# A change to a kernel

A Trainium2 kernel in Tile. Each change is traced through the code before it is run; then its result is given, and at the end why.

## The inputs

From the reference program:

~~~python
D_MODEL = 1024
BATCH = 1
SEQ = 256
DEPTH = 1
MIX_WIDTH = D_MODEL
HEAD_DIM = 64
SWA_Q_HEADS = 8
SWA_KV_HEADS = 2
SWA_GROUP = SWA_Q_HEADS // SWA_KV_HEADS
WINDOW = 128
BLOCK = 128
DIFF_HEADS = 4
DIFF_VDIM = 2 * HEAD_DIM
Q_BLOCK = 128
SWA_Q_COLS = SWA_Q_HEADS * HEAD_DIM
SWA_KV_COLS = SWA_KV_HEADS * HEAD_DIM
DIFF_QK_COLS = DIFF_HEADS * 2 * HEAD_DIM
DIFF_V_COLS = DIFF_HEADS * DIFF_VDIM
IN_COLS = SWA_Q_COLS + 2 * SWA_KV_COLS + 2 * DIFF_QK_COLS + DIFF_V_COLS
SWA_OUT = SWA_Q_HEADS * HEAD_DIM
DIFF_OUT = DIFF_HEADS * DIFF_VDIM
MEM_LEN = 256
CROSS_HEADS = 4
CROSS_HEAD_DIM = D_MODEL // CROSS_HEADS
D_FF = 4 * D_MODEL
ROPE_THETA = 10000.0
NORM_EPS = 1e-5
DEPTH_2 = 2
D_FF_2 = 2816
N_EVEN = (DEPTH_2 + 1) // 2
N_ODD = DEPTH_2 // 2
N_ADA = 9
EPS = 1e-6
NEG_INF = -1e30
CONV_WIDTH = 512
CONV_GROUPS = 8
CONV_TAPS = 3
MLA_HEADS = 8
MLA_NOPE = 64
MLA_ROPE = 32
MLA_V = 64
Q_LORA = 256
KV_LORA = 128
HY_IN = 3 * CONV_WIDTH + Q_LORA + KV_LORA + MLA_ROPE
def setup_inputs(seed=0):
    out = dict(first_inputs(seed))
    for name, value in second_inputs(seed + 1).items():
        if name != "x":
            out[name + "_2"] = value
    return out
def setup_inputs(seed=0):
    import zlib
    import numpy as np
    out = dict(_drawn_inputs(seed))
    spreads = {}
    factors = {'g_mix': 3.006,
     'sinks': 7.919,
     'lambda_q1': 3.711,
     'lambda_k2': 8.0,
     'g_diff': 4.324,
     'g_cross': 8.0,
     'g_mem': 8.0,
     'g_mlp': 3.185,
     'g_final': 2.747,
     'norm_g_2': 5.022,
     'final_g_2': 8.43,
     'hy_q_norm_2': 60.353,
     'hy_kv_norm_2': 64.0,
     'nsa_cmp_pe_2': 57.976,
     'nsa_gate_b_2': 64.0,
     'nsa_cmp_w1_2': 3.115}
    for name, (base, spread) in spreads.items():
        noise = np.random.default_rng([zlib.crc32(name.encode()), seed]).standard_normal(out[name].shape)
        drawn = base * np.exp(spread * noise) if base else spread * noise
        out[name] = __import__('jax').numpy.asarray(drawn.astype(out[name].dtype))
    for name, factor in factors.items():
        out[name] = (out[name] * factor).astype(out[name].dtype)
    return out
~~~

## The kernel

This version passes the check below. Parts that the changes do not touch are left out, as marked.

~~~python
import math
from collections import deque
from contextlib import ExitStack
import numpy as np
import concourse.bass as bass
import concourse.tile as tile
from concourse import mybir
import concourse._compat as _compat
def _warn_once_fixed(msg, *args, **kwargs):
    pass
_compat.warn_once_per_call_stack = _warn_once_fixed
_compat.log.warn_once_per_call_stack = _warn_once_fixed
F = mybir.dt.float32
R = mybir.dt.float32r
# ... lines 15 to 17 left out
OP = mybir.AluOpType
AX = mybir.AxisListType
P = 128
S = 256
D = 1024
KD = D // P
# ... lines 24 to 29 left out
LEAD = 1
HY = 14
NS = 20
# ... lines 33 to 39 stand in the diff
WARM = 13
ADA_FROM = 24
ADA_TO = 90
def _tiles(w):
    K, M = w.shape
    return w.reshape(K // P, P, M // P, P).transpose(0, 2, 1, 3)
def _units(seq):
    T, _, n = seq.shape
    per = 2048 // n
    assert T % per == 0
    u = seq.reshape(T // per, per, P, n).transpose(0, 2, 1, 3)
    return np.ascontiguousarray(u).reshape(T // per, P, per * n)
def pack_pairs(w):
    t = _tiles(w)
    K, M = t.shape[:2]
# ... lines 55 to 77 left out
def layout(i):
# ... lines 79 to 96 left out
    cv = g("w_ckv")[0][:, D:]
# ... lines 98 to 150 left out
def constants():
# ... lines 152 to 164 left out
    kz = np.zeros((P, 32))
# ... lines 166 to 180 left out
    join = lambda xs: np.ascontiguousarray(np.concatenate([x.astype(np.float32) for x in xs], 1))
# ... lines 182 to 184 left out
        self.at, o = {}, 0
# ... lines 186 to 223 left out
class Kernel:
    def __init__(self, tc, ctx, dram, out):
        self.tc, self.nc, self.dram, self.out = tc, tc.nc, dram, out
        pool = lambda n, b, **k: ctx.enter_context(tc.tile_pool(name=n, bufs=b, **k))
        self.const = pool("const", 1)
        self.work = pool("work", 2)
        self.gp = pool("gp", GP)
        self.rawp = pool("rawp", RAW_BUFS)
# ... lines 232 to 240 stand in the diff
        return self.work.tile(shape or [P, S], dt, name=name, tag="t", bufs=9)
    def c(self, name, shape, dt=F):
        return self.const.tile(shape, dt, name=name, tag=name)
    def ps(self, name, shape, tag, bufs=2, dt=F):
        return self.psum.tile(shape, dt, name=name, tag=tag, bufs=bufs)
    def otile(self):
        return self.ps("o", [P, S], "O")
    def act(self, out, in_, func=AF.Copy, **k):
        if func in (AF.Exp, AF.Silu, AF.Sqrt, AF.Sin):
            self.now = func
        return self.nc.scalar.activation(out, in_, func, **k)
# ... lines 252 to 261 left out
    def scaled(self, n, out, in_, scale):
        if n:
# ... lines 264 to 281 stand in the diff
            if s.unit is not None and s.unit not in self.index:
                self.index[s.unit] = len(entries)
                entries.append([(nreg + LEAD, 0) if s.raw else (nreg, 1), s.unit, s.raw, []])
                nreg += not s.raw
            if s.sub is not None:
                e = self.index[s.unit]
                self.subs.append((e, len(entries[e][3])))
                entries[e][3].append(s.sub)
        self.order = sorted(range(len(entries)), key=lambda e: entries[e][0])
# ... lines 291 to 309 left out
    def pump(self, must, ahead=SPLIT_AHEAD):
        while self.next_split <= must + ahead and self.next_split < len(self.subs):
# ... lines 312 to 317 left out
            hi = self.hp.tile([P, 1024], R, name="whi", tag="whi")
            lo = self.hp.tile([P, 1024], R, name="wlo", tag="wlo")
# ... lines 320 to 338 left out
    def run(self, steps):
        self.stream_init(steps)
        s_i = -1
        for s in steps:
# ... lines 343 to 350 left out
            elif s.sub is not None:
# ... lines 352 to 357 left out
                s.fn(*self.parts.pop(s_i))
                if s.lazy:
                    self.pump(s_i, SPLIT_AHEAD + 1 - s.lazy)
            else:
# ... lines 362 to 368 stand in the diff
        def done(pr, ps, behind=True):
            if st is not None and "rbs" not in st:
                st.setdefault("wait", []).append(lambda: done(pr, ps))
            elif pr == head - 1 and behind:
                st["behind"] = lambda: done(pr, ps, False)
            elif pr < head:
                t = [self.g("un") for _ in range(2)]
                b = [self.w("unb", [P, 1], bufs=4) for _ in range(2)]
                for m in range(2):
                    self.nc.vector.tensor_reduce(b[m], ps[m][:, S:S + 2], AX.X, OP.add)
                    self.nc.vector.tensor_tensor(t[m], ps[m][:, :S], st["rbs"], OP.mult)
                    if not biased:
                        self.act(t[m], t[m], AF.Identity, bias=b[m])
                if biased:
                    biased(pr, t, b)
                else:
                    evac(pr, Two(*t))
            else:
                evac(pr, ps)
        for s0 in range(0, total, sub_tiles):
            def fn(hi, lo, s0=s0):
                for t in range(s0, min(s0 + sub_tiles, total)):
                    pr, r = divmod(t, 2 * kc)
# ... lines 392 to 411 stand in the diff
            steps.append(Step(fn, (name, unit0 + u), (o, o + min(sub_tiles, total - s0) * P)))
        return steps
    def singles(self, name, x, kc, evac, early=False):
        steps, state = [], {}
        order = early_order(kc, KD) if early else [(m, k) for m in range(KD) for k in range(kc)]
        for s0 in range(0, KD * kc, 8):
            def fn(hi, lo, s0=s0):
                for t in range(s0, s0 + 8):
                    m, k = order[t]
                    if k == 0:
                        if early and m < KD // 2:
                            if m % 2 == 0:
# ... lines 424 to 434 stand in the diff
            steps.append(Step(fn, (name, u), (o, o + 1024)))
        for n, s in enumerate(steps[-2:]):
            s.lazy, s.quiet = n + 1, True
        return steps
    def rowsteps(self, name, x, width, evac, unit0=0, nk=8, kk=4, sub_k=2, tags=("mm", "mm")):
        steps, state = [], {}
        for k0 in range(0, nk, sub_k):
            def fn(hi, lo, k0=k0):
                if k0 == 0:
                    state["ps"] = [self.ps("mm", [P, 512], t) for t in tags]
                last = k0 + sub_k == nk
                ks = range(k0, k0 + sub_k)
# ... lines 447 to 454 stand in the diff
            steps.append(Step(fn, (name, unit0 + u), (r * width, (r + sub_k) * width)))
        return steps
    def norm_part(self, st, c, n, xc, gain, dst=None):
# ... lines 458 to 464 stand in the diff
            if i == n - 1 or "first" in st:
                self.flush()
        if c in st.get("keep", ()):
            st["xg", c] = self.g("xg")
            nc.gpsimd.tensor_scalar(st["xg", c], xc, gain(c), None, op0=OP.mult)
        gains = st.get("two")
        for key in ("", "2") if gains else ("",):
            sq = self.t("sq")
            if key:
                self.act(sq, xc, AF.Square, scale=gains(c))
            elif st.get("first") and c % 2:
                nc.vector.tensor_mul(sq, xc, xc)
            else:
                self.act(sq, xc, AF.Square)
            if i == n - 1:
                st["last" + key] = sq
            elif i == 0:
# ... lines 482 to 490 left out
    def norm_sum(self, st, width, eps, tag="O", table=None):
        nc = self.nc
        two = "two" in st
        ps = self.ps("ssum", [P, 4], tag)
# ... lines 495 to 521 left out
    def along(self, out, by):
        for tb in range(2):
            self.mm(out[:, tb * P:tb * P + P], by[:, tb:tb + 1].to_broadcast([P, P]), self.eye)
    def norm_bc(self, st, scale=1.0):
        rb = self.ps("rb", [P, S], "S")
        self.along(rb, st["by"])
        st["rbs"] = self.g("rbs") if st.get("own") else self.w("rbs", [P, S], bufs=1)
        self.act(st["rbs"], rb, scale=scale)
        for f in st.pop("wait", ()):
            f()
    def norm_apply(self, st, gain, shift, c0, c1):
        nc = self.nc
        last = None
        for c in range(c0, c1):
            t = self.t("nt")
            if ("xg", c) in st:
# ... lines 538 to 544 stand in the diff
                nc.vector.scalar_tensor_tensor(*last, op0=OP.add, op1=OP.subtract)
# ... lines 546 to 552 stand in the diff
        quiet = lambda xs: [setattr(x, "quiet", True) for x in xs]
        n1 = Step(lambda: self.norm_sum(st, width, eps, table=table))
        n2 = Step(lambda: self.norm_bc(st))
# ... lines 556 to 564 left out
        at = 2 if head == 2 else 3
        st["shift"] = shift
        if "two" not in st and head == 2:
            st["keep"] = range(KD)
        def times_gain():
            for c in range(KD):
                st["xg", c] = self.g("xg")
                self.nc.gpsimd.tensor_scalar(st["xg", c], self.x[:, c, :], gain(c), None, op0=OP.mult)
        out = gs[:1] + [n1] + ([Step(times_gain)] if head == 3 else []) + gs[1:at] + [n2] + gs[at:e - 1]
        out += [ap[0]] + gs[e - 1:e] + [ap[1], Step(behind)] + list(after) + gs[e:]
        quiet(gs[:e + 2])
        return out
# ... lines 577 to 589 stand in the diff
        steps = []
        M = self.M[l]
        def piece(s, q, n):
            kk, b = divmod(n, 2)
            k = 2 * q + kk
            def fn(raw):
                if k == 0 and b == 0:
                    st["acc", s] = self.w("adacc", [P, D], bufs=2)
                half = st["acc", s][:, b * 512:(b + 1) * 512]
                src = raw[:, n * 512:(n + 1) * 512]
                scale = self.sc[:, k:k + 1]
                if k == 0:
                    self.act(half, src, scale=scale)
                elif k in ADA_DVE:
                    nc.vector.scalar_tensor_tensor(half, src, scale, half, op0=OP.mult, op1=OP.add)
                else:
                    self.act(src, src, scale=scale)
                    nc.gpsimd.tensor_tensor(half, half, src, OP.add)
# ... lines 608 to 614 stand in the diff
                        self.mm(ps[32 * g:32 * g + 32, :], self.Z, st["acc", s][:, jh * 512:(jh + 1) * 512])
                n = P if r < 4 else 64
# ... lines 617 to 620 left out
        def post(r):
            def fn():
# ... lines 623 to 629 stand in the diff
                    if s > 8:
                        continue
                    for jh in range(2):
                        g = (2 * s + jh) % 4
                        nc.vector.tensor_add(M[:, s, 4 * jh:4 * jh + 4], tp[:, :, 32 * g],
                                             self.ada_b[:, l, s, 4 * jh:4 * jh + 4])
                    if s in (1, 4, 7):
                        nc.vector.scalar_tensor_tensor(M[:, s, :], M[:, s, :], 1.0, self.norm_g[:, l, s // 3, :],
                                                       op0=OP.add, op1=OP.mult)
                    elif s in (2, 8):
                        nc.vector.tensor_scalar(M[:, s, :], M[:, s, :], 0.5, None, op0=OP.mult)
            return fn
        for s in range(9):
            for q in range(4):
                steps.append([piece(s, q, n) for n in range(4)])
# ... lines 645 to 648 left out
    def with_ada(self, steps):
        units = self.ada_steps(0) + self.ada_steps(1)
        loud = [n for n, s in enumerate(steps) if s.sub is not None and not s.quiet]
        lo, hi = ADA_FROM, len(loud) - ADA_TO
# ... lines 653 to 664 left out
    def scores(self, q, kz, tag="S", mask="caus"):
        ps = self.ps("sc", [P, 3, P], tag)
        if mask == "caus":
            self.mm(ps[:, 0:3:2, :], self.identb, self.mask[:, 0:3:2, :], start=True, stop=False)
        else:
            self.mm(ps, self.identb, self.mask, start=True, stop=False)
        self.mm(ps[:, 0, :], q[:, :P], kz[:, :P], start=False, stop=True)
        self.mm(ps[:, 1:3, :], q[:, P:], kz, start=False, stop=True)
        return ps
    def softmax(self, ps, sink=None, factor=None, roomy=False):
        nc = self.nc
        nm = self.w("nm", [P, 2], bufs=4)
        ps0, ps1 = ps[:, 0, :], ps[:, 1:3, :].rearrange("p a b -> p (a b)")
        nc.vector.tensor_reduce(nm[:, 0:1], ps0, AX.X, OP.max, negate=True)
        nc.vector.tensor_reduce(nm[:, 1:2], ps1, AX.X, OP.max, negate=True)
# ... lines 680 to 686 stand in the diff
        sm = self.w("sm", [P, 2], bufs=4)
        self.act(p[0], ps0, AF.Exp, bias=nm[:, 0:1], accum_out=sm[:, 0:1])
        self.act(p[1], ps1, AF.Exp, bias=nm[:, 1:2], accum_out=sm[:, 1:2])
        se = None
        if sink is not None:
            se = self.w("se", [P, 2], bufs=4)
            self.act(se, nm, AF.Exp, bias=self.sinks[:, sink:sink + 1])
        return p, sm, se, factor
    def inv_sum(self, sm, se, factor):
        nc = self.nc
        if se is not None:
            nc.vector.tensor_add(sm, sm, se)
        r = self.w("r", [P, 2], bufs=4)
        nc.vector.reciprocal(r, sm)
        if factor is not None:
# ... lines 702 to 709 left out
    def transp(self, p, copy=None):
        ps = self.ps("pT", [P, 3, P], "T")
# ... lines 712 to 719 left out
    def rope(self, ps, C, Sn, perm, scale=None, tag="S"):
        raw = self.g("ra")
        self.act(raw, ps)
        def fin(outs):
            nc = self.nc
            rot = self.ps("rot", [P, S], tag)
            self.mm(rot, perm, raw)
            t1 = self.t("rt1")
            t2 = self.t("rt2")
            for t, a, b in ((t1, raw, C), (t2, rot, Sn)):
                if scale is None:
# ... lines 731 to 733 left out
            for rows, dst in outs:
                nc.vector.tensor_add(dst, t1[rows], t2[rows])
        return fin
    def tables_times(self, n, rbs, scale=None):
        out = [self.g("tab") for _ in range(2)]
        for t, a in zip(out, self.tab[n]):
            if scale is None:
                self.nc.vector.tensor_tensor(t, a, rbs, OP.mult)
            else:
# ... lines 743 to 755 stand in the diff
        self.nc.gpsimd.memset(t[z], 0.0)
        return t
    def load_consts(self):
# ... lines 759 to 761 left out
        self.x = self.c("x", [P, KD, S])
# ... lines 763 to 767 left out
        for c in range(2, KD, 2):
# ... lines 769 to 793 left out
    def late_loads(self):
        nc = self.nc
        rowp = self.c("rowp", [P, ROWP.size])
        self.posi = [self.g("posi", I32) for _ in range(2)]
        nc.sync.dma_start(self.posi[0], self.dram["pos"][:, 0, :])
# ... lines 799 to 802 left out
        for n, e in ((0, 384), (384, 640), (640, 896)):
            t = self.w("mtmp", [P, 384], tag="p", bufs=4)
# ... lines 805 to 811 stand in the diff
    def late_consts(self):
        nc = self.nc
# ... lines 814 to 876 left out
    def first_block(self):
        nc = self.nc
        steps = [Step(self.load_consts)]
        st = {}
        xs = lambda c: self.x[:, c, :]
        gcol = lambda n: (lambda c: self.col(n)[:, c:c + 1])
        st["first"] = True
        st0 = st
        def first_part():
            for c in range(KD):
                self.norm_part(st0, c, KD, xs(c), gcol("g_mix"), self.h_dst0)
# ... lines 888 to 890 left out
        self.h_dst0 = self.h_dst()
        steps.append(Step(first_part))
# ... lines 893 to 905 stand in the diff
            if pr == 0:
                pend["tab"] = self.tables_times(0, st0["rbs"])
                pend[0, 0] = self.rope(ps[:, 0, :], *pend["tab"], self.perm64)
                vt = self.t("vat")
                nc.vector.tensor_tensor(vt, ps[:, 1, :], st0["rbs"], OP.mult)
                pend["v"] = vt
            else:
                for m in range(2):
                    pend[pr, m] = self.rope(ps[:, m, :], *pend["tab"], self.perm64, 0.125 if pr < 5 else None)
        def fin_in(pr):
# ... lines 916 to 922 stand in the diff
                    for tb in range(2):
                        nc.tensor.transpose(tp[:, tb, :], vt[:, tb * P:tb * P + P], self.eye)
                    va[0] = self.g("va")
                    self.copy(va[0], tp.rearrange("p a b -> p (a b)"))
                    return
                for m in range(2):
                    if pr < 3:
                        t = qr[2 * (pr - 1) + m] = self.g("qr")
                        outs = [(al, t)]
                    elif pr < 5:
                        t = qd[2 * (pr - 3) + m] = self.g("qd")
                        outs = [(al, t)]
                    else:
                        hd = 2 * (pr - 5) + m
                        for n in range(2):
                            kd[hd, n] = self.zeroed("kd", n)
# ... lines 939 to 951 left out
        for pr in range(2, 7):
# ... lines 953 to 996 left out
        def dN(hd):
            def fn():
# ... lines 999 to 1002 left out
                p1 = self.scale_p(*df.pop((hd, 1)))
# ... lines 1004 to 1011 left out
        def dP(hd):
            def fn():
# ... lines 1014 to 1022 left out
                od = dall["o"][hd]
# ... lines 1024 to 1032 left out
        def dM():
            s = dall["s"]
            nc.vector.reciprocal(s, dall["r"])
            for hd in range(4):
                od = dall["o"][hd]
# ... lines 1038 to 1040 left out
        def dO(hd):
            def fn():
                tp = self.ps("odT", [P, 2, P], "T")
                od = dall["o"][hd]
# ... lines 1045 to 1054 left out
        ck, cv = {}, {}
        def evac_ck(pr, ps):
            for m in range(2):
                ck[2 * pr + m] = self.g("ck")
                nc.vector.tensor_tensor(ck[2 * pr + m], ps[:, m, :], stm["rbs"], OP.mult)
        def evac_cv(half):
            def fn(tb, ps):
                for n in range(2):
                    t = cv[tb, 2 * half + n] = self.g("cv")
                    self.scaled(n, t, ps[:, n * S:(n + 1) * S], stm["rr"][:, tb:tb + 1])
            return fn
        def residual(st, gate, gain, plain=False):
# ... lines 1067 to 1076 stand in the diff
        steps += merge(rest + self.pairs("w_ck", hms, KD, evac_ck, npairs=4), att)
        csteps = []
# ... lines 1079 to 1085 stand in the diff
        def evac_cq(pr, ps):
            for m in range(2):
                t = cq[2 * pr + m] = self.g("cq")
                nc.vector.scalar_tensor_tensor(t, ps[:, m, :], 1.0 / 16, stc["rbs"], op0=OP.mult, op1=OP.mult)
        cqs = self.pairs("w_cq", h, KD, evac_cq, npairs=4, st=stc)
        xa = {}
        def xS(hd, tb):
            def fn():
                ps = self.ps("sc", [P, S], "S")
                for n in range(2):
                    self.mm(ps, cq[2 * hd + n][:, tb * P:tb * P + P], ck[2 * hd + n], start=n == 0, stop=n == 1)
                nm = self.w("nm", [P, 2], bufs=4)
                nc.vector.tensor_reduce(nm[:, 0:1], ps, AX.X, OP.max, negate=True)
                p = self.w("p", [P, 3 * P], bufs=4)
                sm = self.w("sm", [P, 2], bufs=4)
# ... lines 1101 to 1106 left out
        def xT(hd):
            def fn():
                tp = self.ps("pT", [P, 2, S], "T")
# ... lines 1110 to 1137 left out
        stu = {}
        outs = self.singles("w_co", osrc, KD, residual(stu, None, gcol("g_mlp")), True)
        steps += xatt[2:-2] + merge(outs[:2], xatt[-2:]) + outs[2:]
# ... lines 1141 to 1155 stand in the diff
            st["two"] = gcol("g_final")
            g2 = self.c("g2", [P, KD])
            nc.vector.tensor_mul(g2, self.col("g_final"), M[:, 1, :])
            st["gain"] = lambda c: g2[:, c:c + 1]
        steps += self.normed(stu, mlp, eps=1e-5)
        steps.append(Step(two))
        steps += self.singles("w_down", gsrc, 32, residual(st, None, lambda c: st["gain"](c)))
        self.st = st
        def keep_x(c):
            def fn():
# ... lines 1166 to 1168 left out
                nc.vector.scalar_tensor_tensor(xs(c), xs(c), self.col("g_final")[:, c:c + 1], st["rb1"],
                                               op0=OP.mult, op1=OP.mult)
            return Step(fn, late=2 + c)
        self.keep_x = [keep_x(c) for c in range(KD)]
        return steps
    def ff(self, l, f):
        st, nc = self.st, self.nc
        M = self.M[l]
        s0 = 0 if f == 0 else 6
        first, last = (l, f) == (0, 0), (l, f) == (1, 1)
        gain = lambda c: st["gain"](c) if first else M[:, s0 + 1, c:c + 1]
        nxt = {(0, 0): lambda c: self.M[0][:, 4, c:c + 1], (0, 1): lambda c: self.M[1][:, 1, c:c + 1],
               (1, 0): lambda c: self.M[1][:, 4, c:c + 1],
# ... lines 1182 to 1200 stand in the diff
        steps += self.singles(f"w2_{l}{f}", self.gsrc, 22,
                              self.residual(self.st, lambda m: M[:, s0 + 2, m:m + 1], nxt, plain=last))
        return steps
    def hybrid(self):
        st, nc = self.st, self.nc
        M = self.M[0]
        xs = lambda c: self.x[:, c, :]
        h = self.h_src()
        z, y, cqn, ckvn = {}, {}, {}, {}
        stq, stk = {"own": True}, {"own": True}
        pend, q, kz, v = {}, {}, {}, {}
        def evac_z(pr, ps):
            for m in range(2):
# ... lines 1214 to 1220 left out
                elif i == 3:
                    pend["kr"] = self.rope(src, *self.tab[1], self.permM)
                else:
                    c, b = divmod(i - 4, 3)
                    if b == 0:
# ... lines 1226 to 1232 stand in the diff
                        a = self.t("ca")
                        cw = lambda j: self.col("conv")[:, 4 * j + c:4 * j + c + 1]
                        nc.vector.tensor_scalar(a, vp, cw(2), None, op0=OP.mult)
                        for j in (1, 2):
# ... lines 1237 to 1245 stand in the diff
            t = self.g("krr")
            pend.pop("kr")([(slice(0, P), t)])
            for hd in range(8):
# ... lines 1249 to 1258 stand in the diff
        small = lambda: (self.norm_sum(stq, 256, 1e-6), self.norm_sum(stk, 128, 1e-6, "S", AF.Exp))
        def bc():
            self.norm_bc(stq, scale)
            self.norm_bc(stk)
            pend["tab"] = self.tables_times(1, stq["rbs"])
# ... lines 1264 to 1267 left out
        def evac_q(pr, ps):
            if pr == 0:
                q.update({hd: self.g("q") for hd in range(8)})
            for m in range(2):
                if pr == 0:
                    pend[m] = self.rope(ps[:, m, :], *pend["tab"], self.permM, tag="SO"[m])
                else:
                    for e in range(2):
                        rows = slice(64 * e, 64 * e + 64)
                        nc.vector.tensor_tensor(q[4 * pr - 4 + 2 * m + e][0:64], ps[rows, m, :], stq["rbs"][rows],
                                                OP.mult)
        def fin_q(m):
            return Step(lambda: pend.pop(m)([(slice(32 * j, 32 * j + 32), q[4 * m + j][64:96]) for j in range(4)]),
                        late=0.9)
        def evac_k(pr, ps):
            for m in range(2):
# ... lines 1284 to 1297 stand in the diff
        ukv.append(Step(fn_v, ("hy_ukv", 0), (512, 1024)))
        uq = self.pairs("hy_uq", qsrc, 2, evac_q, npairs=3, tags=("mm", "T"))
        steps += uq[:1] + [fin_q(0), fin_q(1)] + zr[:1] + uq[1:] + zr[1:2] + ukv
        at, sw = [], {}
        def mS(hd):
            def fn():
                ps = self.scores(q[hd][0:96], kz[hd][0:96])
# ... lines 1305 to 1314 left out
        def mP(hd):
            def fn():
# ... lines 1317 to 1320 left out
                self.pv(sw["o"][64 * e:64 * e + 64, :], vv(0), vv(1), sw.pop(hd))
                if e == 1:
# ... lines 1323 to 1329 stand in the diff
        steps += merge(at[:-HY], zr[2:]) + merge(at[-HY:], outs[:2]) + outs[2:]
        return steps
    def nsa(self):
        st, nc = self.st, self.nc
        M = self.M[1]
        xs = lambda c: self.x[:, c, :]
        h = self.h_src()
        kb, kz, q, vt, o = {}, {}, {}, {}, {}
        cmp = {}
        def evac_in(pr, ps):
            if pr == 0:
                for m in range(2):
                    t = kb[m] = [self.g("kb"), self.g("kb")]
# ... lines 1343 to 1358 left out
        gate = {}
# ... lines 1360 to 1404 left out
            ps = self.ps("kc", [P, 32], "S")
# ... lines 1406 to 1453 left out
        def cT(half):
            def fn():
                s = cmp.pop(("p", half))
                tp = self.ps("cT", [P, 2, P], "T")
# ... lines 1458 to 1477 left out
        def nP(j, g, b):
            def fn():
# ... lines 1480 to 1483 left out
                if g == 1 and b == 1:
                    self.mm(sw["o"], cmp["v"][j % 4 // 2][:, j % 2, :], cmp["pT", j // 4], start=False)
# ... lines 1486 to 1490 left out
        def first(n):
# ... lines 1492 to 1494 left out
            for r, f in zip(NCMP[n // 16], (cS, cN, cT)):
                if n % 16 == r:
                    out.append(f(n // 16))
            return out
        att = rounds(32, first, lambda n: [nN(*items[n])], lambda n: [nT(*items[n])], lambda n: [nP(*items[n])],
                     lags=NLAGS)
# ... lines 1501 to 1507 stand in the diff
        steps += att[:-NS] + merge(att[-NS:], outs[:2]) + outs[2:]
        return steps
    def finish(self):
        st, nc = self.st, self.nc
        st["keep"] = range(3)
        gain = lambda c: self.col("final_g")[:, c:c + 1]
        def fn():
            rb = self.ps("rb", [P, S], "S")
            self.along(rb, st["by"])
            rbs = self.g("rbs")
            self.act(rbs, rb)
            for c in (4, 6, 0, 2):
                for n in (c, c + 1):
                    if ("xg", n) in st:
                        nc.gpsimd.tensor_tensor(self.x[:, n, :], st["xg", n], rbs, OP.mult)
# ... lines 1523 to 1570 left out
~~~

## The check

Each version is built for the chip and then run in the instruction-level simulator with its race detector on. The run must end, and the outputs must be finite and agree with the reference within bounds. A version can fail by a data race, a semaphore race, a deadlock, NaN or inf, wrong values, a read of memory that it has not written, or a refusal by the build. The simulator fills memory that was never written with NaN and refuses most reads of bytes that still belong to an earlier tile. Tile gives a tile its slot at its first write; tiles of one tag take their slots in the order in which the code first writes them, while other ready work may be reordered; a deadlock over slots is found when the kernel is built.

## Change 1, to the kernel above

~~~diff
--- before.py
+++ after.py
@@ -33,7 +33,9 @@
 ADA_DVE = ()
 ADA_LAGS = (0, 0, 1, 1, 3, 4)
 ADA_GAP = 2
-GP = 64
+GP = 32
+PAIRED = {"un", "posi", "mem", "kz", "ra", "tab", "qr", "qd", "kd", "vd", "ck", "cv", "cq", "xpT", "od", "q", "k", "v",
+          "kb", "xg", "vcz", "p0", "cu"}
 NFILL = (0, 1, 4, 5, 10, 13)
 NCMP = (2, 3, 5), (1, 3, 5)
 NLAGS = (0, 1, 4, 6)
@@ -232,9 +234,23 @@
         self.hp = pool("hp", SPLIT_BUFS)
         self.psum = pool("psum", 2, space=bass.MemoryType.PSUM)
         self.flip, self.now = 0, None
+        self.half = {}
         self.deferred, self.behind = [], None
     def g(self, name, dt=F, shape=None):
-        return self.gp.tile(shape or [P, S], dt, name=name, tag="g")
+        key = (name if name in PAIRED else "", dt)
+        t = self.half.pop(key, None)
+        n = 1
+        if t is None:
+            n = 0
+            t = self.half[key] = self.gp.tile([P, 2, S], dt, name=name, tag="g")
+        ap = t[:, n, :]
+        if shape:
+            names = " ".join(f"d{i}" for i in range(len(shape) - 1))
+            ap = ap.rearrange(f"p ({names}) -> p {names}", **{f"d{i}": x for i, x in enumerate(shape[1:])})
+        return ap
+    def two(self, name):
+        t = self.gp.tile([P, 2, S], R, name=name, tag="g")
+        return t[:, 0, :], t[:, 1, :], t.rearrange("p a b -> p (a b)")
     def w(self, name, shape, dt=F, tag=None, bufs=2):
         return self.work.tile(shape, dt, name=name, tag=tag or name, bufs=bufs)
     def t(self, name, shape=None, dt=F):
@@ -264,18 +280,29 @@
             self.nc.vector.tensor_scalar(out, in_, scale, None, op0=OP.mult)
         else:
             self.act(out, in_, scale=scale)
+    def summed(self, ps):
+        t = self.t("ft")
+        self.nc.vector.tensor_add(t, ps[:, 0, :], ps[:, 1, :])
+        return t
     def split(self, hi, lo, src):
         self.act(hi, src)
         self.nc.vector.tensor_tensor(lo, src, hi.bitcast(F), OP.subtract)
     def mm(self, out, lhsT, rhs, start=True, stop=True):
         self.nc.tensor.matmul(out, lhsT, rhs, start=start, stop=stop, skip_group_check=True)
-    def mm3(self, out, w, x, start, stop, swap=False):
+    def mm3(self, out, w, x, start, stop):
         (wh, wl), (xh, xl) = w, x
-        prod = [(wh, xh), (wh, xl), (wl, xh)]
-        if swap:
-            prod = [(xh, wh), (xh, wl), (xl, wh)]
-        for n, (l, r) in enumerate(prod):
+        for n, (l, r) in enumerate([(xh, wh), (xh, wl), (xl, wh)]):
             self.mm(out, l, r, start=start and n == 0, stop=stop and n == 2)
+    def mm3w(self, out, w, x, start, stop):
+        (wh, wl), (xh, xl) = w, x
+        for n, (l, r) in enumerate([(wh, xh), (wh, xl), (wl, xh)]):
+            self.mm(out, l, r, start=start and n == 0, stop=stop and n == 2)
+    def mm2(self, out, w, x, start, stop):
+        (wh, wl), (xh, _, both) = w, x[:3]
+        self.mm(out.rearrange("p a b -> p (a b)"), wh, both, start=start, stop=False)
+        self.mm(out[:, self.hi_at(x), :], wl, xh, start=False, stop=stop)
+    def hi_at(self, x):
+        return 1 if len(x) > 3 else 0
     def stream_init(self, steps):
         entries, nreg, self.index, self.subs = [], 0, {}, []
         for s in steps:
@@ -362,7 +389,7 @@
                 s.fn()
         assert self.next_dma == len(self.entries) and not self.raws
     def pairs(self, name, x, kc, evac, unit0=0, npairs=None, st=None, head=0, tags=("mm", "mm"),
-              biased=None):
+              biased=None, wide=False):
         steps, state = [], {}
         sub_tiles = 8
         total = npairs * kc * 2
@@ -392,20 +419,24 @@
                     k, m = divmod(r, 2)
                     o = (t - s0) * P
                     w = (hi[:, o:o + P], lo[:, o:o + P])
-                    xh, xl = x[0](k), x[1](k)
-                    fl = dict(start=k == 0, stop=k == kc - 1)
+                    xh, xl = x(k)[:2]
                     if pr < head:
                         if r == 0:
                             state["ps"] = [self.ps("mm", [P, 512], "mm"), self.ps("mmt", [P, 512], "T")]
                         o = state["ps"][m]
-                        xs = self.h[0][:, k, :]
+                        xs = self.h[:, k, S:]
                         self.mm(o[:, :S + 2], w[0], xs, start=k == 0, stop=False)
                         self.mm(o[:, :S], w[0], xl, start=False, stop=False)
                         self.mm(o[:, :S + 2], w[1], xs, start=False, stop=k == kc - 1)
                     else:
-                        if r == 0:
+                        if r == 0 and wide:
+                            state["ps"] = [self.ps("mm", [P, 2, S], "mm"), self.ps("mm", [P, 2, S], "T")]
+                        elif r == 0:
                             state["ps"] = self.ps("mm", [P, 2, S], tags[pr % 2])
-                        self.mm3(state["ps"][:, m, :], w, (xh, xl), start=r == 0, stop=k == kc - 1)
+                        if wide:
+                            self.mm2(state["ps"][m], w, x(k), start=k == 0, stop=k == kc - 1)
+                        else:
+                            self.mm3w(state["ps"][:, m, :], w, (xh, xl), start=r == 0, stop=k == kc - 1)
                     if r == 2 * kc - 1:
                         done(pr, state["ps"])
             u, o = divmod(s0 * P, 2048)
@@ -424,11 +455,14 @@
                                 state["two"] = self.ps("mm", [P, 2, S], "mm")
                             state[m] = state["two"][:, m % 2, :]
                         else:
-                            state[m] = self.ps("mm", [P, S], "S" if early else "mm")
+                            state[m] = self.ps("mm", [P, S], "S") if early else self.ps("mm", [P, 2, S], "mm")
                     o = (t - s0) * P
                     first = k == 0 and not (early and m < KD // 2 and m % 2)
-                    self.mm3(state[m], (hi[:, o:o + P], lo[:, o:o + P]), (x[0](k), x[1](k)),
-                             start=first, stop=k == kc - 1)
+                    w = (hi[:, o:o + P], lo[:, o:o + P])
+                    if early:
+                        self.mm3w(state[m], w, x(k)[:2], start=first, stop=k == kc - 1)
+                    else:
+                        self.mm2(state[m], w, x(k), start=first, stop=k == kc - 1)
                     if k == kc - 1:
                         evac(m, state.pop(m))
             u, o = divmod(s0 * P, 2048)
@@ -447,8 +481,9 @@
                 for k, tb in [(k, tb) for tb in range(2) for k in ks] if last else [(k, tb) for k in ks for tb in range(2)]:
                     o = (k - k0) * width
                     t = slice(tb * P, tb * P + P)
+                    xh, xl = x(k)[:2]
                     self.mm3(state["ps"][tb][:, :width], (hi[:, o:o + width], lo[:, o:o + width]),
-                             (x[0](k)[:, t], x[1](k)[:, t]), start=k == 0, stop=k == nk - 1, swap=True)
+                             (xh[:, t], xl[:, t]), start=k == 0, stop=k == nk - 1)
                     if k == nk - 1:
                         evac(tb, state["ps"][tb])
             u, r = divmod(k0, kk)
@@ -458,7 +493,7 @@
         nc = self.nc
         i = st["i"] = st.get("i", -1) + 1
         if dst is not None:
-            hi, lo = dst(c)
+            hi, lo = dst(c)[:2]
             self.act(hi, xc, AF.Copy, scale=gain(c))
             self.deferred.append(lambda: nc.vector.scalar_tensor_tensor(
                 lo, xc, gain(c), hi.bitcast(F), op0=OP.mult, op1=OP.subtract))
@@ -538,7 +573,7 @@
                 nc.gpsimd.tensor_tensor(t, st.pop(("xg", c)), st["rbs"], OP.mult)
             else:
                 nc.vector.scalar_tensor_tensor(t, self.x[:, c, :], gain(c), st["rbs"], op0=OP.mult, op1=OP.mult)
-            hi, lo = self.h[0][:, c, :S], self.h[1][:, c, :]
+            hi, lo = self.h_part(c)[:2]
             sh = shift(c)
             self.act(hi, t, AF.Identity, bias=sh)
             if last:
@@ -546,7 +581,7 @@
             last = (lo, t, sh, hi.bitcast(F))
         nc.vector.scalar_tensor_tensor(*last, op0=OP.add, op1=OP.subtract)
     def shift_cols(self, sh):
-        hi, lo = self.h[0][:, :, S], self.h[0][:, :, S + 1]
+        hi, lo = self.h[:, :, 2 * S], self.h[:, :, 2 * S + 1]
         self.act(hi, sh)
         self.nc.vector.tensor_tensor(lo, sh, hi.bitcast(F), OP.subtract)
     def normed(self, st, gs, width=D, eps=1e-6, gain=None, shift=None, head=0, table=None, after=()):
@@ -577,13 +612,13 @@
     def h_dst(self):
         def dst(c):
             if c == 0:
-                hi = self.work.tile([P, KD, S + 2], R, name="hhi", tag="hhi", bufs=1)
-                lo = self.work.tile([P, KD, S], R, name="hlo", tag="hlo", bufs=1)
-                self.h = (hi, lo)
-            return self.h[0][:, c, :S], self.h[1][:, c, :]
+                self.h = self.work.tile([P, KD, 2 * S + 2], R, name="h", tag="h", bufs=1)
+            return self.h_part(c)
         return dst
+    def h_part(self, c):
+        return self.h[:, c, S:2 * S], self.h[:, c, :S], self.h[:, c, :2 * S], None
     def h_src(self):
-        return (lambda k: self.h[0][:, k, :S], lambda k: self.h[1][:, k, :])
+        return self.h_part
     def ada_steps(self, l):
         nc = self.nc
         st = {}
@@ -608,7 +643,7 @@
             return Step(fn, (f"ada{l}", 4 * s + q), raw=True, more=n < 3)
         def rows(r):
             def fn():
-                ps = self.ps("ada", [P, 512], "T")
+                ps = self.ps("ada", [P, 512], "O")
                 for s in (2 * r, 2 * r + 1):
                     for jh in range(2) if s < 9 else ():
                         g = (2 * s + jh) % 4
@@ -623,7 +658,7 @@
                 M.have.update((2 * r, 2 * r + 1))
                 n = P if r < 4 else 64
                 sb = st["sb"]
-                tp = self.ps("adat", [P, 4, P], "T")
+                tp = self.ps("adat", [P, 4, P], "O")
                 for c in range(4):
                     nc.tensor.transpose(tp[:, c, :n], sb[c // 2][:n, c % 2 * P:c % 2 * P + P], self.eye[:n, :n])
                 for s in (2 * r, 2 * r + 1):
@@ -680,7 +715,7 @@
         if sink is not None:
             nc.vector.tensor_scalar(nm, nm, self.nsinks[:, sink:sink + 1], None, op0=OP.min)
         if roomy:
-            p = self.g("p0")[:, :P], self.g("p1")
+            p = self.g("p0")[:, :P], self.g("p0")
         else:
             p = self.w("p", [P, 3 * P], bufs=4)
             p = p[:, :P], p[:, P:]
@@ -743,13 +778,14 @@
                 self.nc.vector.scalar_tensor_tensor(t, a, scale, rbs, op0=OP.mult, op1=OP.mult)
         return out
     def split_out(self, ps, name, scale=None):
-        hi, lo = self.g(name + "h", R), self.g(name + "l", R)
+        pair = self.two(name)
+        hi, lo = pair[:2]
         if scale is None:
             self.split(hi, lo, ps)
         else:
             self.act(hi, ps, AF.Copy, scale=scale)
             self.nc.vector.scalar_tensor_tensor(lo, ps, scale, hi.bitcast(F), op0=OP.mult, op1=OP.subtract)
-        return hi, lo
+        return pair
     def zeroed(self, name, keep):
         t = self.g(name)
         z = slice(64, 128) if keep == 0 else slice(0, 64)
@@ -805,7 +841,7 @@
             nc.sync.dma_start(t[:, :e - n], self.dram["cstb"][:, n:e])
             self.mtmp.append((t, n, e))
         nc.sync.dma_start(self.posi[1], self.dram["pos"][:, 1, :])
-        self.mem = [self.g(f"mem{c}") for c in range(KD)]
+        self.mem = [self.g("mem") for c in range(KD)]
         for c in range(KD):
             nc.sync.dma_start(self.mem[c], self.dram["memT"][:, c, :])
         self.issue()
@@ -893,13 +929,13 @@
         h = self.h_src()
         hm = {}
         def mdst(c):
-            hm[c] = (self.g(f"hmh{c}", R), self.g(f"hml{c}", R))
+            hm[c] = self.two("hm")
             return hm[c]
         stm = {"own": True}
         mparts = [Step(lambda c=c: self.norm_part(stm, c, KD, self.mem[c], gcol("g_mem"), mdst)) for c in range(KD)]
         msum = Step(lambda: self.norm_sum(stm, D, 1e-5, table=AF.Exp))
         mbc = Step(lambda: (self.norm_bc(stm), self.more_tables()))
-        hms = (lambda k: hm[k][0], lambda k: hm[k][1])
+        hms = lambda k: hm[k]
         qr, kz, va, qd, kd, vd = {}, {}, {}, {}, {}, {}
         pend = {}
         def evac_in(pr, ps):
@@ -916,7 +952,7 @@
             def fn():
                 al = slice(0, P)
                 if pr == 0:
-                    kz[0], kz[1] = self.zeroed("kz0", 0), self.zeroed("kz1", 1)
+                    kz[0], kz[1] = self.zeroed("kz", 0), self.zeroed("kz", 1)
                     pend.pop((0, 0))([(slice(0, 64), kz[0][0:64]), (slice(64, P), kz[1][64:P])])
                     tp = self.ps("vaT", [P, 2, P], "T")
                     vt = pend.pop("v")
@@ -1067,10 +1103,11 @@
             dst = None if plain else self.h_dst()
             def evac(m, ps):
                 xc = self.x[:, m, :]
-                if gate is None:
-                    nc.vector.tensor_add(xc, ps, xc)
-                else:
-                    nc.vector.scalar_tensor_tensor(xc, ps, gate(m), xc, op0=OP.mult, op1=OP.add)
+                for part in (ps,) if len(ps.shape) == 2 else (ps[:, 0, :], ps[:, 1, :]):
+                    if gate is None:
+                        nc.vector.tensor_add(xc, part, xc)
+                    else:
+                        nc.vector.scalar_tensor_tensor(xc, part, gate(m), xc, op0=OP.mult, op1=OP.add)
                 self.norm_part(st, m, KD, xc, gain, dst)
             return evac
         self.residual = residual
@@ -1079,7 +1116,7 @@
         for half in range(2):
             csteps += self.rowsteps("w_cv", hms, 512, evac_cv(half), unit0=2 * half)
         stc = {}
-        osrc = (lambda k: o[k][0], lambda k: o[k][1])
+        osrc = lambda k: o[k]
         outs = self.singles("w_out", osrc, KD, self.residual(stc, None, gcol("g_cross")), True)
         steps += merge(csteps[:6], datt) + csteps[6:7] + dend[:1] + csteps[7:] + dend[1:2] + merge(outs[:2], dend[2:]) + outs[2:]
         cq = {}
@@ -1141,15 +1178,14 @@
         gg = {}
         def evac_up(pr, ps):
             for m in range(2):
-                t = self.t("ft")
-                nc.vector.scalar_tensor_tensor(t, ps[:, m, :], 0.0, stu["rbs"], op0=OP.max, op1=OP.mult)
+                t = self.summed(ps[m])
+                nc.vector.scalar_tensor_tensor(t, t, 0.0, stu["rbs"], op0=OP.max, op1=OP.mult)
                 self.act(t, t, AF.Square)
-                gh, gl = self.g("gh", R), self.g("gl", R)
-                self.deferred.append(lambda gh=gh, gl=gl, t=t: self.split(gh, gl, t))
-                gg[2 * pr + m] = (gh, gl)
-        gsrc = (lambda k: gg[k][0], lambda k: gg[k][1])
+                g = gg[2 * pr + m] = self.two("gg")
+                self.deferred.append(lambda g=g, t=t: self.split(g[0], g[1], t))
+        gsrc = lambda k: gg[k]
         self.gg, self.gsrc = gg, gsrc
-        mlp = self.pairs("w_up", h, KD, evac_up, npairs=16, st=stu)
+        mlp = self.pairs("w_up", h, KD, evac_up, npairs=16, st=stu, wide=True)
         M = self.M[0]
         st = {}
         def two():
@@ -1182,19 +1218,19 @@
                (1, 1): lambda c: self.col("final_g")[:, c:c + 1]}[l, f]
         gg = self.gg
         def evac(pr, ps, b=None):
-            s = self.t("ft")
             if b:
+                s = self.t("ft")
                 self.act(s, ps[0], AF.Silu, bias=b[0])
                 nc.vector.scalar_tensor_tensor(s, ps[1], b[1], s, op0=OP.add, op1=OP.mult)
             else:
-                self.act(s, ps[:, 0, :], AF.Silu)
-                nc.vector.tensor_mul(s, ps[:, 1, :], s)
-            gh, gl = self.g("gh", R), self.g("gl", R)
-            self.deferred.append(lambda: self.split(gh, gl, s))
-            gg[pr] = (gh, gl)
+                s = self.summed(ps[0])
+                self.act(s, s, AF.Silu)
+                nc.vector.tensor_mul(s, self.summed(ps[1]), s)
+            g = gg[pr] = self.two("gg")
+            self.deferred.append(lambda: self.split(g[0], g[1], s))
         head = 3 if first else 2
         gs = self.pairs(f"w13_{l}{f}", self.h_src(), KD, evac, npairs=22, st=st, head=head,
-                        biased=evac)
+                        biased=evac, wide=True)
         steps = self.normed(st, gs, D, 1e-5 if first else 1e-6, gain, lambda: M[:, s0, :], head, AF.Silu,
                             self.keep_x if first else ())
         self.st = {}
@@ -1226,7 +1262,7 @@
                         t = z["u"] = self.g("cu")
                         self.act(t, src)
                     elif b == 1:
-                        t = z["v"] = self.g("cvv")
+                        t = z["v"] = self.g("cu")
                         nc.vector.tensor_mul(t, src, z["u"])
                     else:
                         vp = z["v"]
@@ -1237,9 +1273,8 @@
                             nc.vector.scalar_tensor_tensor(a[:, j:], vp[:, :S - j], cw(2 - j), a[:, j:],
                                                            op0=OP.mult, op1=OP.add)
                         nc.vector.tensor_mul(a, src, a)
-                        hi, lo = self.g("yh", R), self.g("yl", R)
-                        self.split(hi, lo, a)
-                        y[c] = (hi, lo)
+                        y[c] = self.two("y")
+                        self.split(y[c][0], y[c][1], a)
         scale = 96 ** -0.5
         zs = self.pairs("hy_in", h, KD, evac_z, npairs=8, st=st, head=2)
         def kr_fin():
@@ -1249,10 +1284,10 @@
                 kz[hd] = self.g("k")
                 nc.gpsimd.tensor_copy(kz[hd][64:96], t[64:96])
         def qdst(c):
-            cqn[c] = (self.g("cqh", R), self.g("cql", R))
+            cqn[c] = self.two("cqn")
             return cqn[c]
         def kdst(c):
-            ckvn[c] = (self.g("ckh", R), self.g("ckl", R))
+            ckvn[c] = self.two("ckvn")
             return ckvn[c]
         steps = self.normed(st, zs, D, 1e-6, lambda c: M[:, 4, c:c + 1], lambda: M[:, 3, :], 2)
         i6, i8, i10 = (steps.index(zs[n]) for n in (6, 8, 10))
@@ -1284,14 +1319,14 @@
                 for e in range(2):
                     rows = slice(64 * e, 64 * e + 64)
                     nc.vector.tensor_tensor(kz[4 * pr + 2 * m + e][0:64], ps[rows, m, :], stk["rbs"][rows], OP.mult)
-        qsrc = (lambda k: cqn[k][0], lambda k: cqn[k][1])
-        ksrc = (lambda k: ckvn[k][0], lambda k: ckvn[k][1])
+        qsrc = lambda k: cqn[k]
+        ksrc = lambda k: ckvn[k]
         ukv = self.pairs("hy_ukv", ksrc, 1, evac_k, npairs=2, tags=("mm", "T"))
         def fn_v(hi, lo):
             for tb in range(2):
                 ps = self.ps("mm", [P, 512], ("O", "mm")[tb])
                 t = slice(tb * P, tb * P + P)
-                self.mm3(ps, (hi[:, :512], lo[:, :512]), (ksrc[0](0)[:, t], ksrc[1](0)[:, t]), True, True, swap=True)
+                self.mm3(ps, (hi[:, :512], lo[:, :512]), (ckvn[0][0][:, t], ckvn[0][1][:, t]), True, True)
                 v[tb] = [self.g("v"), self.g("v")]
                 for n in range(2):
                     self.scaled(n, v[tb][n], ps[:, n * S:(n + 1) * S], stk["rr"][:, tb:tb + 1])
@@ -1323,7 +1358,7 @@
                     y[4 + hd // 2] = self.split_out(sw["o"], "o")
             return Step(fn)
         at = rounds(8, lambda n: [mS(n)], lambda n: [mN(n)], lambda n: [mT(n)], lambda n: [mP(n)])
-        ysrc = (lambda k: y[k][0], lambda k: y[k][1])
+        ysrc = lambda k: y[k]
         self.st = {}
         outs = self.singles("hy_out", ysrc, KD, self.residual(self.st, lambda m: M[:, 5, m:m + 1],
                                                               lambda c: M[:, 7, c:c + 1]), True)
@@ -1501,7 +1536,7 @@
         steps = self.normed(st, ins[:5], D, 1e-6, lambda c: M[:, 4, c:c + 1], lambda: M[:, 3, :], 2, AF.Silu)
         steps += ins[5:6] + vs[:2] + [cmp1(0)] + vs[2:3] + [cmp1(1)] + vs[3:] + [cmp2(0), cmp2(1)]
         steps += [Step(gates), Step(cmp3, late=1)]
-        osrc = (lambda k: o[k][0], lambda k: o[k][1])
+        osrc = lambda k: o[k]
         self.st = {}
         outs = self.singles("nsa_out", osrc, KD, self.residual(self.st, lambda m: M[:, 5, m:m + 1],
                                                                lambda c: M[:, 7, c:c + 1]), True)
~~~

### Trace

**Step 1. The hunks in order.**
- `GP` 64→32, set `PAIRED`; tag "g" tiles become [128, 2, 256].
- `g()` hands out halves through `self.half`; `two()` returns hi, lo and both, dtype R.
- `summed`, `mm3` (former swap form), `mm3w` (former default), `mm2`, `hi_at`.
- `pairs`: `wide` uses two [P,2,S] PSUM tiles, tags "mm" and "T"; the head path reads `self.h[:, k, S:]`.
- `singles`: non-early outputs are [P,2,S] through `mm2`.
- `rowsteps`, `norm_part`, `norm_apply`, `shift_cols`, `h_dst`, `h_part`: one tile "h" [P,8,514], lo|hi|shift.
- ada `rows`/`post`: PSUM tag "T"→"O".
- softmax "p1"→"p0"; `split_out`, `mdst`, `qdst`, `kdst`, y, gg use `two`; renames mem, kz, cu.
- `residual` adds both halves; `evac_up` and ff `evac` use `summed`; source lambdas return tuples.

**Step 2. Layout of h.** `h_part` gives hi = columns 256:512, lo = 0:256, both = 0:512, and a fourth item `None`. `shift_cols` writes columns 512 and 513. The head path reads `self.h[:, k, S:]` = 256:514, that is 258 columns of hi plus shift, matching `o[:, :S + 2]`. Size per partition: 8×514×4 = 16448 B; before 8×258×4 + 8×256×4 = 8256 + 8192 = 16448 B. Tag "g": 32×2 KiB = 64×1 KiB. SBUF use is unchanged.

**Step 3. Arithmetic of `mm2`.** For x from h, `both` is lo|hi, so half 0 = wh·xl and half 1 = wh·xh; `hi_at` gives 1 (length 4) and wl·xh is added to half 1. For x from `two`, `both` is hi|lo, `hi_at` gives 0, half 0 = wh·xh + wl·xh, half 1 = wh·xl. Either way the halves sum to the three old products. The output is 512 fp32, one bank. At k=0 the first matmul has `start=True` and covers the whole bank; the second adds on set bits. At k=1..7 (or 21, 31) both add. In wide `pairs` each m has its own tile and `start=k == 0`. The accumulation is right.

**Step 4. Consumers.** `residual`: early singles pass 2-D `ps`, one part; non-early pass 3-D, two parts, and gate·a + gate·b + x equals the old value. Each instruction there takes `part` from PSUM and `xc` from SBUF: one PSUM tensor input. `rowsteps` and `fn_v` call the new `mm3` with (xh,wh),(xh,wl),(xl,wh), identical to the old swap list. Head pairs in ff reach `evac(pr, t, b)` with `b` set and do not call `summed`.

**Step 5. Operands of `summed`.** The line is `self.nc.vector.tensor_add(t, ps[:, 0, :], ps[:, 1, :])`. In `evac_up`, `pairs("w_up", ..., wide=True)` has head 0, so pr=0 goes to `evac(pr, ps)` with `state["ps"] = [self.ps("mm", [P, 2, S], "mm"), self.ps("mm", [P, 2, S], "T")]`. `self.ps` allocates from `self.psum`, so `self.summed(ps[m])` gets both tensor inputs from PSUM, columns 0:256 and 256:512 of one bank. Is that legal on VectorE? The Trainium skill, page "PSUM — Partial Sum Buffer", states that a VectorE instruction may take at most one tensor input from PSUM, and that with two the chip reads the second as zeros without error; pointer scalars are exempt, but neither input here is one. The old lines read one PSUM input each (`ps[:, m, :]` with `stu["rbs"]` in SBUF). This is an operand form the hardware rules do not allow.

**Step 6. How often, and what it would compute.** `evac_up` calls `summed` twice for each pr=0..15: 32 instructions. ff `evac` calls it twice for each pr from head to 21: 38 in the first ff (head 3), 40 in each other. The code is traced unconditionally at build time, so the instruction exists on every schedule. Were it executed as the chip does, x comes from h, half 1 holds wh·xh + wl·xh and would be read as zero; t would hold only the small wh·xl, the MLP output would be near zero: finite and wrong. The builder's check itself is not printed.

**Step 7. PSUM space.** Tags mm, T, S, O at `bufs=2`, one bank each: 8 banks. "mm" and "T" already held [P,512]; "O" now holds [P,512] and [P,4,128], 2 KiB, still one bank. No growth.

**Step 8. PSUM slots.** Could ada work block a wide group? Wide pairs hold one "mm" and one "T" tile over 16 tile steps, two sub-steps; pr=1 takes the second slots, pr=2 needs pr=0 evacuated, which `done` issues at r=15, or after `norm_bc` via `st["wait"]`. For w_up head is 0; if `normed` places `n2` after `gs[1:at]` with at=3 for it too, gs[0..2] cover pr=0 and half of pr=1: two slots per tag, and `rb` uses "S", `ssum` uses "O". In that case it fits exactly. Ada moved to "O", so it no longer competes for "T"; it shares with attention `otile`s, whose lifetimes lie in lines left out.

**Step 9. Halves of tag "g".** A slot is released only when both halves are finished. Unpaired names share key ("", dt): "rbs", "va", "krr" and others can share a tile whose second half is handed out much later, holding a slot. w_down needs all 32 chunks: `gg[0..31]`, each a whole `two` tile, which is 32 slots of GP=32; the old code needed 64 of 64. gg[31] needs every other "g" tile released. A tile with half 0 from the first block and half 1 still pending in `self.half`: a later write to half 1 (for example `rbs` under key "") keeps it live across w_down, leaving 31 slots. Printed counts for paired names are even (mem 8, kz 2, ck 8, cv 8, cq 8, tab pairs); "ra" is 1 + 2×6 = 13 in `evac_in`, odd unless omitted lines change it, and its next use is `pend["kr"]` in `hybrid`. Non-early `singles` reads all k for m=0..7, so gg[0] is not released before gg[31] is written. If the count is odd, this is a slot deadlock found at scheduling. The range of pr and other `g` calls lie in omitted lines; `0.125 if pr < 5` and `range(2, 7)` suggest pr up to 6. Correction to the count: pr=0 gives one, pr=1..6 give twelve, and omitted code may add calls, so parity remains open.

**Step 10. Reads of unwritten halves.** `both` is read only after `split` writes hi and lo; w_down and w2 read gg through deferred splits as before. `g("p0")[:, :P]` reads only what Exp wrote. `mm2` on h reads 0:512, written by `norm_part` or `norm_apply`. No new unwritten byte is read, and dependencies on shared tiles are tracked by Tile.

**Step 11. Weighing.** Certain on every schedule: the two-PSUM-input `tensor_add` of step 5. It is emitted during tracing, before scheduling on exit from the TileContext, so a refusal of the operand comes ahead of the possible slot deadlock of step 9. If the builder let it through, the deadlock would be next, then wrong values as in step 6. The forecast is a refusal by the build at `summed`.

Verdict before the run: the build refuses it (chance of passing: 9 in 100).

### Result

The version was refused by the build.

~~~text
AssertionError: tensor_tensor: in0 and in1 cannot both be in PSUM; an instruction reads at most one non-scalar input from PSUM (copy one to SBUF first)
  line 398, in <lambda>: st.setdefault("wait", []).append(lambda: done(pr, ps))
  line 414, in done: evac(pr, ps)
  line 1181, in evac_up: t = self.summed(ps[m])
  line 285, in summed: self.nc.vector.tensor_add(t, ps[:, 0, :], ps[:, 1, :])
~~~

## Trying a fix

Step 5 found it: in0 and in1 of line 285 are both PSUM halves, reached through evac_up at 1181. One half must pass through SBUF inside summed, which cures every caller. Step 9's likely odd "ra" half must also be let go before gg takes all 32 slots.

~~~diff
--- before.py
+++ after.py
@@ -283,5 +283,6 @@
     def summed(self, ps):
         t = self.t("ft")
-        self.nc.vector.tensor_add(t, ps[:, 0, :], ps[:, 1, :])
+        self.act(t, ps[:, 0, :])
+        self.nc.vector.tensor_add(t, ps[:, 1, :], t)
         return t
     def split(self, hi, lo, src):
@@ -1178,4 +1179,6 @@
         gg = {}
         def evac_up(pr, ps):
+            if pr == 0:
+                self.half.clear()
             for m in range(2):
                 t = self.summed(ps[m])
~~~

The add now reads one PSUM half and the SBUF tile "ft", so the refusal goes and the sum is unchanged. Clearing `self.half` only forgets unused halves, so their tiles can be released before the 32 `gg` tiles fill GP. The main risk is another slot deadlock: longer-lived paired tiles earlier under "g", or ada tiles that now share "O" with attention in left-out lines. Chance of passing: 66 in 100.

The patched version passed the check.

The run confirms that `summed` with one PSUM input passes, though not on a chip. The patch cures the fault and keeps the wide pairs; the add now waits for a ScalarE copy. `self.half.clear()` gives up pending second halves, which stay unused. No run shown has the mended `summed` without that hunk, so "must also be let go" is unproven; the odd "ra" half rests on left-out lines, a guess marked "likely".

## Why change 1 failed

An instruction reads at most one non-scalar input from PSUM: the build checks this while the code is traced, and the Trainium skill, page "PSUM — Partial Sum Buffer", states it for VectorE. Before the change, `evac_up` paired one PSUM operand, `ps[:, m, :]`, with `stu["rbs"]` in SBUF, so the rule was kept.

On a chip. The build refuses this version, so no program exists and nothing reaches a chip.

The trace in hindsight. Step 5 decided it. The doubt of step 6, where the builder's check was not printed, is settled: the check exists and fires at the first call of `summed`. Steps 8 and 9 rested partly on left-out lines: step 8 assumes that the `w_up` call, which passes no `gain` and no `shift`, reaches the printed end of `normed`. Step 11 says that the deadlock would be next, which goes further than step 9, where the parity was left open. The slot deadlock suspected in step 9 was not tested for the refused version, because the refusal came before scheduling. The patched version clears `self.half` at pr=0 of `evac_up`, so it does not show whether that deadlock would have come. It keeps ada on tag "O", and no failure appeared there.

To carry over. Check the memory of each tensor input of a VectorE instruction, pointer scalars aside: at most one may be in PSUM. When a change splits a matmul result over two parts of PSUM and adds them on VectorE, one part can go to SBUF first, or the parts can be added one at a time to an SBUF tile.
